# A change to a kernel

A Trainium2 kernel in Tile. Each change is traced through the code before it is run; then its result is given, and at the end why.

## The inputs

From the reference program:

~~~python
D_MODEL = 1024
BATCH = 1
SEQ = 512
DEPTH = 2
DEC_BATCH = 8
DEC_SEQ = 8
PAST_LEN = 4096
PAGE_SIZE = 128
D_MIX = D_MODEL
DN_HEAD_DIM = 128
DN_WIDTH = D_MIX // 2
DN_HEADS = DN_WIDTH // DN_HEAD_DIM
DN_CONV = 4
DN_CHUNK = 64
POOL_WINDOWS = (2, 4, 8, 16)
POOL_GROUPS = len(POOL_WINDOWS)
POOL_WIDTH = D_MIX // 4
POOL_GROUP_DIM = POOL_WIDTH // POOL_GROUPS
POOL_BUF = max(POOL_WINDOWS) - 1
SC_WIDTH = D_MIX - DN_WIDTH - POOL_WIDTH
SC_CONV = 3
D_FF = 2816
FFN_CONV = 3
EPS = 1e-6
SPLITS = (3 * DN_WIDTH, DN_WIDTH, DN_HEADS, DN_HEADS, POOL_WIDTH, SC_WIDTH, SC_WIDTH, SC_WIDTH)
D_IN = sum(SPLITS)
kernel_name = "hybrid_delta_pool_shortconv_decoder_step"
_drawn_inputs = setup_inputs
def setup_inputs(seed: int = 0) -> dict:
    key = jax.random.key(seed)
    ks = iter(jax.random.split(key, 32))
    def nrm(shape, scale=1.0):
        return jax.random.normal(next(ks), shape, jnp.float32) * scale
    dt = jnp.exp(jax.random.uniform(next(ks), (DEPTH, DN_HEADS), jnp.float32,
                                    minval=math.log(1e-3), maxval=math.log(1e-1)))
    return {
        "x_prompt": nrm((BATCH, SEQ, D_MODEL)),
        "x_sample": nrm((DEC_BATCH, DEC_SEQ, D_MODEL)),
        "state_delta": nrm((DEPTH, DEC_BATCH, DN_HEADS, DN_HEAD_DIM, DN_HEAD_DIM), 0.1),
        "state_delta_conv": nrm((DEPTH, DEC_BATCH, DN_CONV - 1, 3 * DN_WIDTH)),
        "state_pool": nrm((DEPTH, DEC_BATCH, POOL_BUF, POOL_WIDTH)),
        "state_sconv": nrm((DEPTH, DEC_BATCH, SC_CONV - 1, SC_WIDTH)),
        "state_ffn_conv": nrm((DEPTH, DEC_BATCH, FFN_CONV - 1, D_FF)),
        "norm_mix": 1.0 + nrm((DEPTH, D_MODEL), 0.05),
        "w_in": nrm((DEPTH, D_MODEL, D_IN), D_MODEL ** -0.5),
        "dn_conv_w": nrm((DEPTH, DN_CONV, 3 * DN_WIDTH), 0.5),
        "dn_a_log": jnp.log(jax.random.uniform(next(ks), (DEPTH, DN_HEADS), jnp.float32, minval=1.0, maxval=16.0)),
        "dn_dt_bias": dt + jnp.log(-jnp.expm1(-dt)),
        "dn_out_norm": 1.0 + nrm((DEPTH, DN_HEAD_DIM), 0.05),
        "pool_w": nrm((DEPTH, POOL_GROUPS, POOL_GROUP_DIM, POOL_GROUP_DIM), POOL_GROUP_DIM ** -0.5),
        "pool_scale": 0.5 + nrm((DEPTH, POOL_WIDTH), 0.1),
        "sconv_w": nrm((DEPTH, SC_CONV, SC_WIDTH), 0.5),
        "w_out": nrm((DEPTH, D_MIX, D_MODEL), D_MIX ** -0.5),
        "norm_ffn": 1.0 + nrm((DEPTH, D_MODEL), 0.05),
        "w_ffn_gate": nrm((DEPTH, D_MODEL, D_FF), D_MODEL ** -0.5),
        "ffn_conv_w": nrm((DEPTH, FFN_CONV, D_FF), 0.5),
        "w_ffn_up": nrm((DEPTH, D_MODEL, D_FF), D_MODEL ** -0.5),
        "w_ffn_down": nrm((DEPTH, D_FF, D_MODEL), D_FF ** -0.5),
        "final_norm": 1.0 + nrm((D_MODEL,), 0.05),
    }
def setup_inputs(seed=0):
    import zlib
    import numpy as np
    out = dict(_drawn_inputs(seed))
    spreads = {}
    factors = {}
    for name, (base, spread) in spreads.items():
        noise = np.random.default_rng([zlib.crc32(name.encode()), seed]).standard_normal(out[name].shape)
        drawn = base * np.exp(spread * noise) if base else spread * noise
        out[name] = __import__('jax').numpy.asarray(drawn.astype(out[name].dtype))
    for name, factor in factors.items():
        out[name] = (out[name] * factor).astype(out[name].dtype)
    return out
~~~

## The kernel

This version passes the check below. Parts that the changes do not touch are left out, as marked.

~~~python
from contextlib import ExitStack
import numpy as np
import concourse.bass as bass
import concourse.tile as tile
from concourse import mybir
F32 = mybir.dt.float32
F32R = mybir.dt.float32r
F16 = mybir.dt.float16
I32 = mybir.dt.int32
AF = mybir.ActivationFunctionType
ALU = mybir.AluOpType
L = 2
D = 1024
KT = D // 128
NP_TOK = 512
SB, ST = 8, 8
NT = NP_TOK + SB * ST
HC = NT // 2
# ... lines 19 to 24 left out
HALVES = ((0, HC), (HC, NT))
# ... lines 26 to 71 left out
class _Weights:
    def __init__(self, nc, pool, order, loads, splits, bufs):
        self.nc, self.pool, self.order = nc, pool, order
        self.loads, self.splits, self.bufs = loads, splits, bufs
        self.raw, self.parts = {}, {}
# ... lines 77 to 81 left out
        self.raw[i] = r
    def _split(self, i):
        nk = self.order[i][1]
        r = self.raw.pop(i)
        hi = self.pool.tile([128, 4, 128], F32R, tag="whi", name=f"whi{i}", bufs=self.bufs)
# ... lines 87 to 95 left out
    def need(self, i):
        n = len(self.order)
        while self.ns < min(n, i + self.splits + 1):
            while self.nl < min(n, self.ns + 1):
                self._load(self.nl)
                self.nl += 1
            self._split(self.ns)
            self.ns += 1
            while self.nl < min(n, self.ns + self.loads):
                self._load(self.nl)
                self.nl += 1
        return self.parts[i]
class _Trunk:
    MG = 2
# ... lines 110 to 115 left out
    def add(self, gen, when=None, tail=False):
        s = dict(gen=gen, when=when, tail=tail, done=False, due=self.t)
        self.streams.append(s)
        return s
    def _advance(self, s):
# ... lines 121 to 124 left out
        try:
            d = next(s["gen"])
# ... lines 127 to 139 left out
    def tick(self):
        for _ in range(self.burst):
# ... lines 142 to 144 left out
    def drain(self, *ss):
        while not all(s["done"] for s in ss):
            assert self._round(lambda s: True)
    def finish(self, s):
        while not s["done"]:
            assert self._advance(s)
    def flush(self):
        while self._round(lambda s: s["tail"]):
            pass
    def psum(self, name="ps"):
        return self.pps.tile([128, 512], F32, tag="ps", name=name, bufs=8)
    def small(self, n, name, bufs=2, dt=F32):
        return self.psm.tile([128, n], dt, tag=f"{name}", name=name, bufs=bufs)
    def c(self, n, p=128, lo=0, hi=None):
        a, b = _C[n]
        return self.const[0:p, a + lo:(b if hi is None else a + hi)]
    def p(self, l, n, lo=0, hi=None):
        a, b = _P[n]
        return self.prm[l][:, a + lo:(b if hi is None else a + hi)]
# ... lines 164 to 171 left out
    def rsqrt(self, v, n, name):
        V = self.nc.vector
        y = self.small(n, name + "_y")
        xh = self.small(n, name + "_xh")
        t = self.small(n, name + "_t")
        V.tensor_scalar(out=y.bitcast(I32), in0=v.bitcast(I32), scalar1=-0.5, scalar2=1597463007.0,
                        op0=ALU.mult, op1=ALU.add)
        V.tensor_scalar(out=xh, in0=v, scalar1=-0.5, scalar2=None, op0=ALU.mult)
        for _ in range(3):
            V.tensor_tensor(out=t, in0=y, in1=y, op=ALU.mult)
            V.tensor_tensor(out=t, in0=t, in1=xh, op=ALU.mult)
            V.scalar_tensor_tensor(out=y, in0=t, scalar=1.5, in1=y, op0=ALU.add, op1=ALU.mult)
        return y
    def mm3(self, out, w, kk, x, k, cols, start, stop):
        hi, lo = w
        xh, xl = x
        a, b = cols
        self.mm(out, hi[:, kk, :], xh[:, k, a:b], start=start, stop=False)
        self.mm(out, hi[:, kk, :], xl[:, k, a:b], start=False, stop=False)
        self.mm(out, lo[:, kk, :], xh[:, k, a:b], start=False, stop=stop)
    def group(self, g, x, evac, between=None):
# ... lines 193 to 200 left out
        ps = {}
# ... lines 202 to 205 left out
        def run(mi, pi, hs):
            w = self.W.need(piece(mi, pi))
            for kk, k in enumerate(ks[pi]):
                for h in hs:
                    self.mm3(get(mi, h)[:, 0:HC], w, kk, x, k, HALVES[h], k == k0, k == k1)
# ... lines 211 to 226 left out
        else:
            for h in (0, 1):
# ... lines 229 to 236 left out
                else:
                    for mi, m in enumerate(ms):
                        for pi in range(np_):
                            run(mi, pi, (h,))
# ... lines 241 to 246 stand in the diff
        if k == 0:
            nc.scalar.activation(out=self.sqacc[:, a:b], in_=xr[:, k, a:b], func=AF.Square)
        else:
            sq = self.pns.tile([128, HC], F32, tag="nsq", name="nsq", bufs=2)
# ... lines 251 to 257 stand in the diff
        ps = self.psum()
        for i, o in enumerate((0, 128, HC - 128)):
            self.mm(ps[:, 2 * i:2 * i + 2], self.sqacc[:, t0 + o:t0 + o + 128], self.c("ones", hi=2))
        v = self.small(3, "nv")
        V.tensor_scalar(out=v, in0=ps[:, 0:6].rearrange("p (a b) -> p a b", b=2)[:, :, 0],
                        scalar1=1.0 / D, scalar2=EPS, op0=ALU.mult, op1=ALU.add)
        r = self.rsqrt(v, 3, "n")
        dg = self.pns.tile([128, HC], F32, tag="ndg", name="ndg", bufs=1)
        for i in range(3):
            w = min(128, HC - 128 * i)
            V.tensor_scalar(out=dg[:, 128 * i:128 * i + w], in0=self.c("ident", lo=128 - w, hi=128),
                            scalar1=r[:, i:i + 1], scalar2=None, op0=ALU.mult)
        yield 2.5
# ... lines 271 to 295 stand in the diff
        n = 1
        for d in shape:
            n *= d
        words = n // 2 if dt == F16 else n
        key = (region, name)
        if key not in self.places:
            spots = []
            for _ in range(bufs):
                for t in range(len(self.regions[region])):
                    if self.used.get((region, t), 0) + words <= self.sizes[region]:
                        o = self.used.get((region, t), 0)
                        self.used[region, t] = o + words
                        spots.append((t, o))
# ... lines 309 to 323 left out
    def temp(self, name="tmp"):
        return self.ptm.tile([128, 711], F32, tag="tmp", name=name, bufs=5)
    def pad(self, name="pad"):
        return self.ptm.tile([128, 603], F32, tag="pad", name=name, bufs=2)
    def sample_view(self, t, pad, n0, n):
        s = pad + NP_TOK
        return t[:, s:s + SB * (pad + ST)].rearrange("p (b e) -> p b e", e=pad + ST)[:, :, n0:n0 + n]
# ... lines 331 to 333 left out
    def put_half(self, t, pad, h, ps, op):
        if h == 0:
            op(t[:, pad:pad + HC], ps[:, 0:HC], (0, HC))
        else:
# ... lines 338 to 343 stand in the diff
        nc.scalar.activation(out=out[:, 0:n], in_=t[:, 0:n], func=AF.Copy, scale=w[:, 0:1])
        yield 0.8
        for i in range(1, pad + 1):
            nc.vector.scalar_tensor_tensor(out=out[:, 0:n], in0=t[:, i:i + n], scalar=w[:, i:i + 1], in1=out[:, 0:n],
                                           op0=ALU.mult, op1=ALU.add)
    def conv_sample(self, t, pad):
        s = NP_TOK + pad
        return t[:, s:s + SB * (pad + ST)].rearrange("p (b e) -> p b e", e=pad + ST)[:, :, 0:ST]
    @staticmethod
    def seq(t, a=NP_TOK, b=NT):
        return t[..., a:b].rearrange("p (b e) -> p b e", e=ST)
    def mixer(self, l, xn, groups):
        nc, V = self.nc, self.nc.vector
        self.l = l
        pm = self.pm
        self.KQ = self.bigtile("KQ", F32)
        self.VZ = self.bigtile("VZ", F32)
        K, Q, Vv, Z = self.KQ[:, 0:4], self.KQ[:, 4:8], self.VZ[:, 0:4], self.VZ[:, 4:8]
        self.K, self.Q, self.V, self.Z = K, Q, Vv, Z
        st = {}
        for n, w in (("conv", (12, SB, 3)), ("pool", (2, SB, 15)), ("sconv", (2, SB, 2))):
            st[n] = pm.tile([128, *w], F32, tag="st" + n, name="st" + n)
            nc.gpsimd.dma_start(out=st[n], in_=self.a["st_" + n][l])
        pst = {n: pm.tile([128, *w], F32, tag="pst" + n, name="pst" + n)
               for n, w in (("conv", (12, 3)), ("pool", (2, 15)), ("sconv", (2, 2)))}
        ready = self.ready = dict(k=False, q=False, v=False, z=False, gates=False, rq=False)
# ... lines 370 to 377 stand in the diff
        def qkv(m, h, ps):
            if h == 0:
# ... lines 380 to 386 stand in the diff
            yield 0.5
            keep("conv", m, t, 3)
            cv = self.temp("cv")
            n = NP_TOK + SB * 11
            yield from self.conv(t, 3, cv, self.p(l, "cw", 4 * m, 4 * m + 4))
            yield 2.2
            th = self.temp("th")
            nc.scalar.activation(out=th[:, 0:n], in_=cv[:, 0:n], func=AF.Tanh, scale=0.5)
            yield 0.8
            dst = (K, Q, Vv)[m // 4][:, m % 4]
            V.scalar_tensor_tensor(out=dst[:, 0:NP_TOK], in0=th[:, 0:NP_TOK], scalar=1.0, in1=cv[:, 0:NP_TOK],
                                   op0=ALU.add, op1=ALU.mult)
            V.scalar_tensor_tensor(out=self.seq(dst), in0=self.conv_sample(th, 3), scalar=1.0,
                                   in1=self.conv_sample(cv, 3), op0=ALU.add, op1=ALU.mult)
            if m < 8:
                yield 1.0
                sq = self.temp("sq")
                nc.scalar.activation(out=sq[:, 0:NT], in_=dst, func=AF.Square)
# ... lines 405 to 408 left out
            elif m == 11:
                ready["v"] = True
                nc.gpsimd.dma_start(out=self.o["p_conv"][l], in_=pst["conv"])
                nc.gpsimd.dma_start(out=self.o["s_conv"][l], in_=st["conv"])
        def zgate(m, h, ps):
# ... lines 414 to 423 stand in the diff
            j = m - 16
            if h == 0:
                self.drain(self.s_v)
# ... lines 427 to 433 stand in the diff
            yield 0.6
            keep("pool", j, e, 15)
            n = 711
            src = e
            for w in ((1,) if j == 0 else (1, 2, 4)):
                s = self.temp(f"ps{w}")
                a = 2 * w - 1
                V.tensor_tensor(out=s[:, a:n], in0=src[:, a:n], in1=src[:, a - w:n - w], op=ALU.add)
                src = s
                yield 0.8
            w = 2 if j == 0 else 8
            t = self.temp("pt")
            V.scalar_tensor_tensor(out=t[:, 15:n], in0=src[:, 15 - w:n - w], scalar=self.c("wsel", lo=j, hi=j + 1),
                                   in1=src[:, 15:n], op0=ALU.mult, op1=ALU.add)
            yield 0.8
            d = self.temp("pd")
            V.scalar_tensor_tensor(out=d[:, 15:n], in0=t[:, 15:n], scalar=self.c("winv", lo=j, hi=j + 1),
                                   in1=e[:, 15:n], op0=ALU.mult, op1=ALU.subtract)
            f = self.small(15, "pf")
            V.tensor_tensor(out=f, in0=t[:, 15:30], in1=self.c("ptab", lo=15 * j, hi=15 * j + 15), op=ALU.mult)
            V.tensor_tensor(out=d[:, 15:30], in0=f, in1=e[:, 15:30], op=ALU.subtract)
# ... lines 455 to 461 left out
        def sconv(m, h, ps):
            j, kind = (m - 18) // 3, (m - 18) % 3
            a, b = HALVES[h]
# ... lines 465 to 471 stand in the diff
                    self.fill_pads(cur["cx"], 2, st["sconv"][:, j])
                t, sx = cur["cx"], cur["sx"]
                def mul(dst, src, cols):
                    y = sx[:, cols[0]:cols[1]]
                    if cols[0] == NP_TOK:
                        y = y.rearrange("p (b e) -> p b e", e=ST)
                    V.tensor_tensor(out=dst, in0=src, in1=y, op=ALU.mult)
                self.put_half(t, 2, h, ps, mul)
                if h == 1:
# ... lines 481 to 487 stand in the diff
            else:
                sc = cur["sc"]
                dst = Vv[:, 2 + j]
                if h == 0:
                    V.tensor_tensor(out=dst[:, 0:HC], in0=ps[:, 0:HC], in1=sc[:, 0:HC], op=ALU.mult)
                else:
                    n = NP_TOK - HC
                    V.tensor_tensor(out=dst[:, HC:NP_TOK], in0=ps[:, 0:n], in1=sc[:, HC:NP_TOK], op=ALU.mult)
# ... lines 496 to 501 stand in the diff
                self.add(zgate(m, h, ps), tail=True)
            elif m < 18:
                pool(m, h, ps)
            else:
                self.add(sconv(m, h, ps), tail=True)
        self.xn = xn
# ... lines 508 to 516 left out
        wraw = pm.tile([128, KT, 8], F32, tag="wab", name="wab")
# ... lines 518 to 520 left out
        for gi, g in enumerate(groups):
            if gi == 0:
                self.group(g, xn, evac, self.boundary)
                self.regions["X"] = [self.px.tile([128, KT * NT], F32, name="vs", tag="x")]
                if l == 0:
                    V.tensor_copy(self.identr, self.c("ident"))
                    for j in range(L):
# ... lines 528 to 537 left out
            else:
                self.group(g, xn, evac)
    def pool_out(self, j, d, h):
        l = self.l
        pw = self.p(l, "pw", 128 * j, 128 * j + 128)
        ps = self.psum()
        if h == 0:
            self.mm(ps[:, 0:HC], pw, d[:, 15:15 + HC])
        else:
            n = NP_TOK - HC
            self.mm(ps[:, 0:n], pw, d[:, 15 + HC:15 + NP_TOK])
            self.mm(ps[:, n:HC], pw, self.sample_view(d, 15, 15, ST))
        a, b = HALVES[h]
        self.nc.scalar.activation(out=self.V[:, j, a:b], in_=ps[:, 0:HC], func=AF.Copy,
                                  scale=self.p(l, "pscale", j, j + 1))
    def sumsq(self, m, sq):
# ... lines 554 to 563 left out
        ps = self.psum()
        for c in range(5):
            a, b = 128 * c, min(NT, 128 * c + 128)
            self.mm(ps[0:b - a, 2 * c:2 * c + 2], sq[:, a:b], self.c("ones", hi=2))
# ... lines 568 to 572 left out
    def gates(self, l):
        nc, V, S = self.nc, self.nc.vector, self.nc.scalar
        pm = self.pm
        w = pm.tile([128, KT, 16], F32R, tag="wabs", name="wabs")
        S.activation(out=w[:, :, 0:8], in_=self.wab, func=AF.Copy)
        V.tensor_tensor(out=w[:, :, 8:16], in0=self.wab, in1=w[:, :, 0:8].bitcast(F32), op=ALU.subtract)
        yield self.lat
        abf = self.temp("abf")
        for a, b in HALVES:
            ps = self.psum()
            for k in range(KT):
# ... lines 584 to 590 stand in the diff
            a, b = 128 * c, min(NT, 128 * c + 128)
            self.mm(ps[0:b - a, 8 * c:8 * c + 8], abf[0:16, a:b], self.c("sel", 16))
        ab = self.small(40, "ab", bufs=1)
        nc.gpsimd.memset(ab, 0.0)
# ... lines 595 to 601 left out
        S.activation(out=ea, in_=self.p(l, "alog"), func=AF.Exp)
        x = self.small(20, "gx", bufs=1)
        V.tensor_tensor(out=x, in0=av, in1=self.p(l, "dtb"), op=ALU.add)
        th = self.small(20, "gth", bufs=1)
        S.activation(out=th, in_=bv, func=AF.Tanh, scale=0.5)
        ax = self.small(20, "gax", bufs=1)
        S.activation(out=ax, in_=x, func=AF.Abs)
        e = self.small(20, "ge", bufs=1)
        S.activation(out=e, in_=ax, func=AF.Exp, scale=-1.0)
        den = self.small(20, "gden", bufs=1)
        V.tensor_scalar(out=den, in0=e, scalar1=2.0, scalar2=None, op0=ALU.add)
        V.reciprocal(out=den, in_=den)
        s = self.small(20, "gs", bufs=1)
        V.tensor_tensor(out=s, in0=e, in1=den, op=ALU.mult)
        w = self.small(20, "gw", bufs=1)
        V.tensor_tensor(out=w, in0=s, in1=s, op=ALU.mult)
        q = self.small(20, "gq", bufs=1)
        V.tensor_scalar(out=q, in0=w, scalar1=1.0 / 17, scalar2=None, op0=ALU.mult)
        for n in (15, 13, 11, 9, 7, 5, 3):
            V.scalar_tensor_tensor(out=q, in0=q, scalar=1.0 / n, in1=w, op0=ALU.add, op1=ALU.mult)
        V.scalar_tensor_tensor(out=q, in0=q, scalar=1.0, in1=s, op0=ALU.add, op1=ALU.mult)
        V.tensor_scalar(out=x, in0=x, scalar1=0.0, scalar2=None, op0=ALU.max)
        V.scalar_tensor_tensor(out=x, in0=q, scalar=2.0, in1=x, op0=ALU.mult, op1=ALU.add)
        g = self.small(20, "g", bufs=1)
        V.scalar_tensor_tensor(out=g, in0=x, scalar=-1.0, in1=ea, op0=ALU.mult, op1=ALU.mult)
        self.beta = self.small(20, "beta", bufs=1)
        V.tensor_scalar(out=self.beta, in0=th, scalar1=0.5, scalar2=0.5, op0=ALU.mult, op1=ALU.add)
        yield self.lat
        ps = self.psum()
# ... lines 631 to 640 left out
        S.activation(out=self.egc, in_=self.gc, func=AF.Exp)
    def knorm(self, l):
        nc, V = self.nc, self.nc.vector
        self.c1 = self.small(20, "c1", bufs=1)
        V.tensor_scalar(out=self.c1, in0=self.beta, scalar1=0.5, scalar2=None, op0=ALU.mult)
        self.c2 = self.small(20, "c2", bufs=1)
        V.scalar_tensor_tensor(out=self.c2, in0=self.beta, scalar=-1.0, in1=self.egc, op0=ALU.mult, op1=ALU.mult)
        v = self.small(20, "kv", bufs=1)
        V.tensor_scalar(out=v, in0=self.ssk, scalar1=4.0 * EPS, scalar2=None, op0=ALU.add)
        r = self.rsqrt(v, 20, "kr")
        yield self.lat
        for h in range(NH):
# ... lines 653 to 656 left out
            nc.tensor.transpose(p1[:, 0:64], r[0:64, 16 + h:17 + h].to_broadcast([64, 128]), self.c("ident", 64, hi=64))
            self.t += 0.55
            k = self.K[:, h]
            V.tensor_tensor(out=k[:, 0:NP_TOK], in0=k[:, 0:NP_TOK], in1=p0, op=ALU.mult)
            V.tensor_tensor(out=k[:, NP_TOK:NT], in0=k[:, NP_TOK:NT], in1=p1[:, 0:64], op=ALU.mult)
# ... lines 662 to 664 left out
        V = self.nc.vector
        v = self.small(20, "qv", bufs=1)
        V.tensor_scalar(out=v, in0=self.ssq, scalar1=4.0 * EPS, scalar2=None, op0=ALU.add)
        r = self.rsqrt(v, 20, "qr")
        self.rq = self.small(20, "rq", bufs=1)
        V.tensor_scalar(out=self.rq, in0=r, scalar1=128.0 ** -0.5, scalar2=None, op0=ALU.mult)
        self.rq2 = self.small(20, "rq2", bufs=1)
        V.scalar_tensor_tensor(out=self.rq2, in0=self.rq, scalar=1.0 / 128, in1=self.rq, op0=ALU.mult, op1=ALU.mult)
        return
        yield
    def tri(self, l, pr, par, chunks):
        nc, V, S = self.nc, self.nc.vector, self.nc.scalar
# ... lines 677 to 679 left out
        for c in chunks:
# ... lines 681 to 687 left out
            idn = self.c("ident", n, hi=n)
# ... lines 689 to 800 left out
    def vtrans(self, l):
        nc = self.nc
        for c in (4, 0, 1, 2, 3):
# ... lines 804 to 809 left out
            for h in range(NH):
                nc.scalar.activation(out=vc[0:n, h], in_=ps[0:n, 128 * h:128 * h + 128], func=AF.Copy,
                                     scale=self.c1[0:n, 4 * c + h:4 * c + h + 1])
            self.vc[c] = vc
            yield self.lat
    def outnorm(self, l, c, hs, ov, junk):
        nc, V, S, T = self.nc, self.nc.vector, self.nc.scalar, self.nc.tensor
# ... lines 817 to 827 left out
        V.tensor_tensor(out=v, in0=ms, in1=self.rq2[:, r:r + nh], op=ALU.mult)
        V.tensor_scalar(out=v, in0=v, scalar1=EPS, scalar2=None, op0=ALU.add)
        f = self.rsqrt(v, nh, nm)
        V.tensor_tensor(out=f, in0=f, in1=self.rq[:, r:r + nh], op=ALU.mult)
        V.tensor_tensor(out=ov[0:n], in0=ov[0:n], in1=f[0:n].unsqueeze(2).to_broadcast([n, nh, 128]), op=ALU.mult)
# ... lines 833 to 835 left out
        ps = self.psum()[:, 0:nh * n].rearrange("p (h i) -> p h i", i=n)
# ... lines 837 to 839 left out
        V.scalar_tensor_tensor(out=z, in0=ps, scalar=self.onorm[l], in1=z, op0=ALU.mult, op1=ALU.mult)
    def delta(self, l):
        nc, V, S, T = self.nc, self.nc.vector, self.nc.scalar, self.nc.tensor
        ident = self.c("ident")
        def tl(name, bufs=1):
# ... lines 845 to 848 left out
        for c in range(4):
# ... lines 850 to 898 left out
            self.s_out.append(s)
            yield 1.6
    def sample(self, l):
        nc, V, S, T = self.nc, self.nc.vector, self.nc.scalar, self.nc.tensor
        pm = self.pm
        n = SB * ST
# ... lines 905 to 909 left out
        def tl(name, bufs=1):
            return self.carve(name, (1, 128), F32, bufs, "S")[0:n]
# ... lines 912 to 929 left out
        for h in range(NH):
# ... lines 931 to 935 left out
            pv = ps[:, 0:128].rearrange("p (e b t) -> p e b t", e=2, t=ST)
            kq = self.KQ.rearrange("p (e h) t -> p e h t", e=2)[:, :, h, NP_TOK:NT]
            for b in range(SB):
                self.mm(pv[:, :, b, :], st[h][:, b], kq[:, :, ST * b:ST * b + ST])
            self.t += 1.4
            T.transpose(ps[0:n, 384:512], self.K[:, h, NP_TOK:NT], ident)
            kd = tl("skd", 2)
            S.activation(out=kd[:, 0], in_=ps[0:n, 384:512], func=AF.Copy,
                         scale=ek[0:n, 2 * SB + h % 2:2 * SB + h % 2 + 1])
            sk = self.carve("sk", (2, n), region="S")
            S.activation(out=sk, in_=ps[:, 0:128].rearrange("p (e t) -> p e t", e=2), func=AF.Copy)
# ... lines 947 to 952 left out
            S.activation(out=ov[:, 0], in_=ps[0:n, 256:384], func=AF.Copy, scale=self.egc[0:n, r:r + 1])
# ... lines 954 to 956 left out
            S.activation(out=vp[:, 0], in_=ps[0:n, 0:128], func=AF.Copy)
# ... lines 958 to 960 left out
            self.s_out.append(self.add(self.outnorm(l, 4, [h], ov, rh)))
            self.s_out.append(self.add(update(h, st[h], kd, vp)))
# ... lines 963 to 969 left out
    def plan(self):
        a = self.a
        MG = self.MG
        k8 = [[0, 1, 2, 3], [4, 5, 6, 7]]
        phases, order = [], []
        def phase(name, l, ap, groups):
            out = []
            for ms, ks, mode in groups:
                out.append(dict(ms=ms, ks=ks, mode=mode, piece0=len(order)))
                mp = [(m, p) for m in ms for p in range(len(ks))] if mode in ("normal", "splitm") else \
                    [(m, p) for p in range(len(ks)) for m in ms]
                for m, p in mp:
                    order.append((ap(m, ks[p]), len(ks[p])))
            phases.append((name, l, out))
        for l in range(L):
# ... lines 985 to 990 left out
            for g, (j0, j1) in enumerate(FGS):
                ms = list(range(2 * j0, 2 * j1))
                first = [(ms[0:MG], k8, "split")] if g == 0 else [([m], k8, "normal") for m in ms[0:MG]]
                phase(f"gu{g}", l, lambda m, ks: a["w_gu"][l, m][:, ks[0]:ks[-1] + 1, :],
                      first + [([m], k8, "normal") for m in ms[MG:]])
# ... lines 996 to 1001 left out
                phase(f"dn{g}", l, lambda m, ks, j=j0: a["w_dn"][l, m][:, j + ks[0]:j + ks[-1] + 1, :], gr)
        self.phases = phases
        return order
# ... lines 1005 to 1011 stand in the diff
        E = ctx.enter_context
        self.pc = E(tc.tile_pool(name="const", bufs=1))
        self.psm = E(tc.tile_pool(name="small", bufs=2))
        self.pw = E(tc.tile_pool(name="w", bufs=2))
        self.pns = E(tc.tile_pool(name="norm", bufs=2))
        self.pbig = E(tc.tile_pool(name="big", bufs=4))
        self.px = E(tc.tile_pool(name="x", bufs=1))
        self.pm = E(tc.tile_pool(name="mix", bufs=1))
        self.ptm = E(tc.tile_pool(name="temp", bufs=2))
        self.pps = E(tc.tile_pool(name="psum", bufs=8, space=bass.MemoryType.PSUM))
        dram = E(tc.tile_pool(name="spill", bufs=1, space=bass.MemoryType.DRAM))
# ... lines 1023 to 1028 stand in the diff
        def residual():
            return self.px.tile([128, KT, NT], F32, name="xr", tag="x")
        pool = self.pm
        xr = residual()
        self.const = self.pc.tile([128, NCONST], F32, name="consts")
        self.prm = [self.pc.tile([128, NPARAM], F32, name=f"prm{l}") for l in range(L)]
        c0 = _C["tu"][0]
        nc.scalar.dma_start(out=self.const[:, 0:c0], in_=a["consts"][:, 0:c0])
        for h, (t0, t1) in enumerate(HALVES):
            for k in range(0, KT, 2):
                (nc.sync if k % 4 else nc.scalar).dma_start(
                    out=xr[:, k:k + 2, t0:t1], in_=a["x"][k:k + 2, :, t0:t1].rearrange("k p t -> p k t"))
        self.W.prefetch()
# ... lines 1042 to 1054 stand in the diff
        ph = iter(self.phases)
        for l in range(L):
            name, _, groups = next(ph)
            self.regions["M"] = [self.px.tile([128, KT * NT], F32, name=f"m{j}", tag=t) for j, t in enumerate(("hh", "hl"))]
            self.regions["S"] = [self.pm.tile([128, self.sizes["S"]], F32, name="ms", tag="ms")]
            self.mixer(l, xn, groups)
            oh, ol = self.bigtile("oh"), self.bigtile("ol")
            def split(k):
                src = self.VZ[:, k - 4 if k >= 4 else k + 4]
                S.activation(out=oh[:, k], in_=src, func=AF.Copy)
                V.tensor_tensor(out=ol[:, k], in0=src, in1=oh[:, k].bitcast(F32), op=ALU.subtract)
# ... lines 1066 to 1069 left out
            def between(pi):
                if pi == 1:
                    self.flush()
                    while any(not s["done"] for s in self.s_out):
# ... lines 1074 to 1076 left out
                    scope["xr"] = residual()
                    for k in range(KT):
                        nc.gpsimd.dma_start(out=scope["xr"][:, k, :], in_=xsrc[k])
            xn = (None, None)
            box = {}
            def evac_out(m, h, ps):
                self.add(out_tail(m, h, ps), tail=True)
            def out_tail(m, h, ps):
                xr = scope["xr"]
# ... lines 1086 to 1097 stand in the diff
            xr = scope["xr"]
            xn = box["xn"]
            stf = pool.tile([128, FT, SB, 2], F32, name="stf", tag="stf")
            nc.gpsimd.dma_start(out=stf, in_=a["st_ffn"][l])
            pstf = pool.tile([128, FT, 2], F32, name="pstf", tag="pstf")
            hh = self.px.tile([128, FM, NT], F32R, name="hh", tag="hh")
            hl = self.px.tile([128, FM, NT], F32R, name="hl", tag="hl")
            cur = {}
            nf = NP_TOK + SB * 10
            def evac_gu(m, h, ps):
                j, up = m // 2, m % 2
                if not up:
                    if h == 0:
# ... lines 1111 to 1117 stand in the diff
                    self.add(up_tail(j, h, ps), lambda: (j, "s") in cur, tail=True)
            def gate_tail(j, t):
                yield 0.6
                nc.gpsimd.tensor_copy(pstf[:, j, :], t[:, NP_TOK:NP_TOK + 2])
                nc.gpsimd.tensor_copy(stf[:, j], self.sample_view(t, 2, ST, 2))
                cv = self.temp("gcv")
                yield from self.conv(t, 2, cv, self.p(l, "fw", 3 * j, 3 * j + 3))
                yield 1.6
                th = self.temp("gth")
                S.activation(out=th[:, 0:nf], in_=cv[:, 0:nf], func=AF.Tanh, scale=0.5)
# ... lines 1128 to 1147 stand in the diff
                    V.tensor_tensor(out=hl[:, jj], in0=p[:, 0:NT], in1=hh[:, jj].bitcast(F32), op=ALU.subtract)
            last_g = len(FGS) - 1
            def dn_tail(g, m, h, ps):
                c0, c1 = HALVES[h]
                V.scalar_tensor_tensor(out=xr[:, m, c0:c1], in0=ps[:, 0:HC], scalar=0.5, in1=xr[:, m, c0:c1],
                                       op0=ALU.mult, op1=ALU.add)
                if g < last_g:
                    return
# ... lines 1156 to 1172 stand in the diff
                    self.group(gr, xn, evac_gu, self.boundary if g == 0 and gi == 0 else None)
                if g == last_g:
                    nc.gpsimd.dma_start(out=self.o["p_ffn"][l], in_=pstf)
                    nc.gpsimd.dma_start(out=self.o["s_ffn"][l], in_=stf)
                _, _, groups = next(ph)
# ... lines 1178 to 1181 left out
            if l + 1 < L:
                xn = box["xn"]
                xsrc = spill
            else:
                self.drain(*self.s_norm)
# ... lines 1187 to 1189 left out
_OUTS = [("y", (KT, 128, NT)), ("p_delta", (L, 128, NH, 128)), ("p_conv", (L, 128, 12, 3)), ("p_pool", (L, 128, 2, 15)),
         ("p_sconv", (L, 128, 2, 2)), ("p_ffn", (L, 128, FT, 2)), ("s_delta", (L, NH, 128, SB, 128)),
         ("s_conv", (L, 128, 12, SB, 3)), ("s_pool", (L, 128, 2, SB, 15)), ("s_sconv", (L, 128, 2, SB, 2)),
         ("s_ffn", (L, 128, FT, SB, 2))]
def _pack(i):
    i = {k: np.asarray(v) for k, v in i.items()}
    a = {}
    x = np.concatenate([i["x_prompt"].reshape(NP_TOK, D), i["x_sample"].reshape(SB * ST, D)])
    a["x"] = x.T.reshape(KT, 128, NT)
# ... lines 1199 to 1204 left out
    sx, sb, sc = (w[:, :, 2312 + 256 * j:2568 + 256 * j] for j in range(3))
    s = [t[:, :, 128 * j:128 * j + 128] for j in range(2) for t in (sx, sc, sb)]
    a["w_in"] = tiles(np.concatenate([k, q, v, z, pin] + s, axis=2))
    a["w_ab"] = ab.reshape(L, KT, 128, 8).transpose(0, 2, 1, 3)
    a["w_out"] = tiles(i["w_out"])
    g, u = tiles(i["w_ffn_gate"]), tiles(i["w_ffn_up"])
    a["w_gu"] = np.stack([g, u], axis=2).reshape(L, 2 * FT, 128, KT, 128)
# ... lines 1212 to 1216 left out
    sd = i["state_delta_conv"].reshape(L, SB, 3, 3, 512)[:, :, :, kqv].reshape(L, SB, 3, 1536)
# ... lines 1218 to 1222 left out
    p = np.zeros((L, 128, NPARAM), np.float32)
    def put(n, v):
        p[:, :, _P[n][0]:_P[n][1]] = v
    def cols(t):
        return t.reshape(L, -1, 128).transpose(0, 2, 1)
# ... lines 1228 to 1230 left out
    put("gmix", cols(i["norm_mix"]))
    put("gffn", cols(i["norm_ffn"]))
    put("gfin", np.broadcast_to(i["final_norm"].reshape(8, 128).T, (L, 128, 8)))
    put("cw", taps(i["dn_conv_w"].reshape(L, 4, 3, 512)[:, :, kqv].reshape(L, 4, 1536)))
    put("alog", np.broadcast_to(np.tile(i["dn_a_log"], (1, 5))[:, None, :], (L, 128, 20)))
    put("dtb", np.broadcast_to(np.tile(i["dn_dt_bias"], (1, 5))[:, None, :], (L, 128, 20)))
    put("onorm", i["dn_out_norm"][:, :, None])
    put("pscale", cols(i["pool_scale"]))
    put("sw", taps(i["sconv_w"]))
    put("fw", taps(i["ffn_conv_w"]))
    bd = np.zeros((L, 128, 2, 128), np.float32)
# ... lines 1242 to 1244 left out
    put("pw", bd.reshape(L, 128, 256))
# ... lines 1246 to 1248 left out
def _unpack(r):
    y = r["y"].reshape(D, NT).T
# ... lines 1251 to 1256 left out
    def conv(t):
        t = feat(t)
        return t.reshape(t.shape[:3] + (3, 512))[:, :, :, kqv].reshape(t.shape)
    outs = (y[:NP_TOK].reshape(1, NP_TOK, D), y[NP_TOK:].reshape(SB, ST, D),
            r["p_delta"].transpose(0, 2, 1, 3)[:, None], conv(r["p_conv"]), feat(r["p_pool"]), feat(r["p_sconv"]),
            feat(r["p_ffn"]), r["s_delta"].transpose(0, 3, 1, 2, 4), conv(r["s_conv"]), feat(r["s_pool"]),
            feat(r["s_sconv"]), feat(r["s_ffn"]))
    return tuple(np.ascontiguousarray(t) for t in outs)
def kernel(**inputs):
    import concourse.bacc as bacc
    from concourse.bass_utils import run_bass_kernel_spmd
# ... lines 1268 to 1277 left out
    return _unpack({n: np.asarray(res[f"out_{n}_dram"]) for n, _ in _OUTS})
~~~

## The check

Each version is built for the chip and then run in the instruction-level simulator with its race detector on. The run must end, and the outputs must be finite and agree with the reference within bounds. A version can fail by a data race, a semaphore race, a deadlock, NaN or inf, wrong values, a read of memory that it has not written, or a refusal by the build. The simulator fills memory that was never written with NaN and refuses most reads of bytes that still belong to an earlier tile. Tile gives a tile its slot at its first write; tiles of one tag take their slots in the order in which the code first writes them, while other ready work may be reordered; a deadlock over slots is found when the kernel is built.

## Change 1, to the kernel above

~~~diff
--- before.py
+++ after.py
@@ -241,6 +241,13 @@
                         evac(m, h, ps[mi, h])
                 if between:
                     between(h + 2)
+    def raw(self, xr, g, k, h, dst):
+        a, b = HALVES[h]
+        hi = dst[0][:, k, a:b]
+        self.nc.scalar.activation(out=hi, in_=xr[:, k, a:b], func=AF.Copy, scale=g[:, k:k + 1])
+        yield 0.4
+        self.nc.vector.scalar_tensor_tensor(out=dst[1][:, k, a:b], in0=xr[:, k, a:b], scalar=g[:, k:k + 1],
+                                            in1=hi.bitcast(F32), op0=ALU.mult, op1=ALU.subtract)
     def square(self, xr, k, h):
         a, b = HALVES[h]
         nc = self.nc
@@ -251,7 +258,7 @@
             nc.scalar.activation(out=sq, in_=xr[:, k, a:b], func=AF.Square)
             yield 0.7
             nc.vector.tensor_tensor(out=self.sqacc[:, a:b], in0=self.sqacc[:, a:b], in1=sq, op=ALU.add)
-    def norm(self, xr, g, h, dst, out=None):
+    def norm(self, h, xr=None, g=None, out=None):
         nc, V = self.nc, self.nc.vector
         yield 0.6
         t0 = HALVES[h][0]
@@ -271,25 +278,16 @@
         R = self.psum()
         self.mm(R[:, 0:HC], self.c("ones", hi=1).to_broadcast([128, 128]), dg)
         a, b = HALVES[h]
-        pend = []
-        def low():
-            k, xn = pend.pop(0)
-            V.tensor_tensor(out=dst[1][:, k, a:b], in0=xn, in1=dst[0][:, k, a:b].bitcast(F32), op=ALU.subtract)
+        if out is None:
+            nc.scalar.activation(out=self.R[:, a:b], in_=R[:, 0:HC], func=AF.Copy)
+            return
         yield 0.3
         for k in range(KT):
-            xn = self.pns.tile([128, HC], F32, tag="nx", name="nx", bufs=3)
-            V.scalar_tensor_tensor(out=xn, in0=xr[:, k, a:b], scalar=g[:, k:k + 1], in1=R[:, 0:HC],
+            y = self.temp("y")
+            V.scalar_tensor_tensor(out=y[:, 0:HC], in0=xr[:, k, a:b], scalar=g[:, k:k + 1], in1=R[:, 0:HC],
                                    op0=ALU.mult, op1=ALU.mult)
-            if out is not None:
-                nc.gpsimd.dma_start(out=out[k, :, a:b], in_=xn)
-            else:
-                nc.scalar.activation(out=dst[0][:, k, a:b], in_=xn, func=AF.Copy)
-                pend.append((k, xn))
-            if len(pend) > 1 or (pend and k == KT - 1):
-                low()
+            nc.sync.dma_start(out=out[k, :, a:b], in_=y[:, 0:HC])
             yield 0.4
-        while pend:
-            low()
     def bigtile(self, name, dt=F32R):
         return self.pbig.tile([128, KT, NT], dt, tag="big", name=name, bufs=4)
     def carve(self, name, shape, dt=F32, bufs=1, region="M"):
@@ -338,6 +336,11 @@
             n = NP_TOK - HC
             op(t[:, pad + HC:pad + NP_TOK], ps[:, 0:n], (HC, NP_TOK))
             op(self.sample_view(t, pad, pad, ST), ps[:, n:HC].rearrange("p (b e) -> p b e", e=ST), (NP_TOK, NT))
+    def scaled(self, dst, src, cols):
+        r = self.R[:, cols[0]:cols[1]]
+        if cols[0] == NP_TOK:
+            r = self.seq(self.R)
+        self.nc.vector.tensor_tensor(out=dst, in0=src, in1=r, op=ALU.mult)
     def conv(self, t, pad, out, w):
         nc = self.nc
         n = NP_TOK + SB * (pad + ST)
@@ -370,8 +373,6 @@
         self.ssk, self.ssq = None, None
         cur = {}
         done = {"kq": 0}
-        def copy(dst, src, _):
-            nc.scalar.activation(out=dst, in_=src, func=AF.Copy)
         def keep(name, j, t, pad):
             nc.gpsimd.tensor_copy(pst[name][:, j, :], t[:, NP_TOK:NP_TOK + pad])
             nc.gpsimd.tensor_copy(st[name][:, j], self.sample_view(t, pad, ST, pad))
@@ -380,7 +381,7 @@
                 cur["t", m] = self.pad("pad")
                 self.fill_pads(cur["t", m], 3, st["conv"][:, m])
             t = cur["t", m]
-            self.put_half(t, 3, h, ps, copy)
+            self.put_half(t, 3, h, ps, self.scaled)
             if h == 1:
                 self.add(qkv_tail(m, t), tail=True)
         def qkv_tail(m, t):
@@ -414,10 +415,12 @@
             j = m - 12
             a, b = HALVES[h]
             th = self.temp("zth")
-            nc.scalar.activation(out=th[:, 0:HC], in_=ps[:, 0:HC], func=AF.Tanh, scale=0.5)
+            z = Z[:, j, a:b]
+            self.scaled(z, ps[:, 0:HC], (a, b))
             yield 0.6
-            V.scalar_tensor_tensor(out=Z[:, j, a:b], in0=th[:, 0:HC], scalar=1.0, in1=ps[:, 0:HC],
-                                   op0=ALU.add, op1=ALU.mult)
+            nc.scalar.activation(out=th[:, 0:HC], in_=z, func=AF.Tanh, scale=0.5)
+            yield 0.6
+            V.scalar_tensor_tensor(out=z, in0=th[:, 0:HC], scalar=1.0, in1=z, op0=ALU.add, op1=ALU.mult)
             if j == 3 and h == 1:
                 ready["z"] = True
         def pool(m, h, ps):
@@ -427,7 +430,7 @@
                 cur["p"] = self.temp("pe")
                 self.fill_pads(cur["p"], 15, st["pool"][:, j])
             e = cur["p"]
-            self.put_half(e, 15, h, ps, copy)
+            self.put_half(e, 15, h, ps, self.scaled)
             if h == 1:
                 self.add(pool_tail(j, e), tail=True)
         def pool_tail(j, e):
@@ -465,7 +468,9 @@
             if kind == 0:
                 if h == 0:
                     cur["sx"] = self.temp("sx")
-                nc.scalar.activation(out=cur["sx"][:, a:b], in_=ps[:, 0:HC], func=AF.Copy)
+                t = cur["sx"][:, a:b]
+                self.scaled(t, ps[:, 0:HC], (a, b))
+                V.tensor_tensor(out=t, in0=t, in1=self.R[:, a:b], op=ALU.mult)
             elif kind == 1:
                 if h == 0:
                     cur["cx"] = self.pad("cx")
@@ -481,7 +486,11 @@
                     yield 1.0
                     keep("sconv", j, t, 2)
                     cur["sc"] = self.temp("sc")
-                    yield from self.conv(t, 2, cur["sc"], self.p(l, "sw", 3 * j, 3 * j + 3))
+                    sc = cur["sc"]
+                    yield from self.conv(t, 2, sc, self.p(l, "sw", 3 * j, 3 * j + 3))
+                    V.tensor_tensor(out=sc[:, 0:NP_TOK], in0=sc[:, 0:NP_TOK], in1=self.R[:, 0:NP_TOK], op=ALU.mult)
+                    V.tensor_tensor(out=self.conv_sample(sc, 2), in0=self.conv_sample(sc, 2), in1=self.seq(self.R),
+                                    op=ALU.mult)
                     if j == 1:
                         nc.gpsimd.dma_start(out=self.o["p_sconv"][l], in_=pst["sconv"])
                         nc.gpsimd.dma_start(out=self.o["s_sconv"][l], in_=st["sconv"])
@@ -496,6 +505,7 @@
                     V.tensor_tensor(out=self.seq(dst), in0=ps[:, n:HC].rearrange("p (b e) -> p b e", e=ST),
                                     in1=self.conv_sample(sc, 2), op=ALU.mult)
         def evac(m, h, ps):
+            self.finish(self.s_norm[h])
             if m < 12:
                 qkv(m, h, ps)
             elif m < 16:
@@ -584,7 +594,7 @@
                 for x in self.xn:
                     self.mm(ps[0:16, 0:HC], w[:, k, :], x[:, k, a:b], start=k == 0 and x is self.xn[0],
                             stop=k == KT - 1 and x is self.xn[1])
-            S.activation(out=abf[0:16, a:b], in_=ps[0:16, 0:HC], func=AF.Copy)
+            V.tensor_tensor(out=abf[0:16, a:b], in0=ps[0:16, 0:HC], in1=self.R[0:16, a:b], op=ALU.mult)
             yield self.lat
         ps = self.psum()
         for c in range(5):
@@ -1005,7 +1015,8 @@
     def boundary(self, h):
         if h in (0, 1):
             self.flush()
-            self.finish(self.s_norm[h])
+            if self.s_raw:
+                self.finish(self.s_raw.pop(0))
     def build(self):
         nc, tc, ctx, a = self.nc, self.tc, self.ctx, self.a
         V, S = nc.vector, nc.scalar
@@ -1023,6 +1034,7 @@
         spill = dram.tile([KT, 128, NT], F32, name="spill")
         E(tc.manual_schedule())
         self.W = _Weights(nc, self.pw, self.plan(), 2, 2, 2 * self.MG + 2)
+        self.R = self.pns.tile([128, NT], F32, name="rn", tag="rn", bufs=1)
         self.sqacc = self.pns.tile([128, NT], F32, name="sqacc", tag="sqacc", bufs=1)
         self.places, self.used, self.regions = {}, {}, {}
         self.sizes = dict(M=KT * NT, X=KT * NT, S=1152)
@@ -1042,13 +1054,17 @@
         nc.scalar.dma_start(out=self.prm[0], in_=a["params"][0])
         nc.scalar.dma_start(out=self.const[:, c0:], in_=a["consts"][:, c0:])
         nc.scalar.dma_start(out=self.prm[1], in_=a["params"][1])
-        self.s_norm = []
         xn = (self.bigtile("xh"), self.bigtile("xl"))
-        for h in (0, 1):
+        def start(h):
             for k in range(KT):
-                for _ in self.square(xr, k, h):
-                    pass
-            self.s_norm.append(self.add(self.norm(xr, self.p(0, "gmix"), h, xn)))
+                yield from self.raw(xr, self.p(0, "gmix"), k, h, xn)
+        def first(h):
+            for k in range(KT):
+                yield from self.square(xr, k, h)
+            yield from self.norm(h)
+        self.W.need(0)
+        self.s_raw = [self.add(start(h)) for h in (0, 1)]
+        self.s_norm = [self.add(first(h)) for h in (0, 1)]
         self.identr = self.pc.tile([128, 128], F16, name="identr")
         self.onorm = [self.pc.tile([128, 1], F32, name=f"onorm{l}") for l in range(L)]
         xsrc = a["x"]
@@ -1086,12 +1102,14 @@
                 c0, c1 = HALVES[h]
                 V.tensor_tensor(out=xr[:, m, c0:c1], in0=xr[:, m, c0:c1], in1=ps[:, 0:HC], op=ALU.add)
                 yield 0.6
+                if m == 0 and h == 0:
+                    box["xn"] = (self.bigtile("fh"), self.bigtile("fl"))
+                yield from self.raw(xr, self.p(l, "gffn"), m, h, box["xn"])
                 yield from self.square(xr, m, h)
                 if m == 7:
                     if h == 0:
-                        box["xn"] = (self.bigtile("fh"), self.bigtile("fl"))
                         self.s_norm = [None, None]
-                    self.s_norm[h] = self.add(self.norm(xr, self.p(l, "gffn"), h, box["xn"]))
+                    self.s_norm[h] = self.add(self.norm(h))
             _, _, groups = next(ph)
             for gi, g in enumerate(groups):
                 self.group(g, (oh, ol), evac_out, between if gi == 0 else None)
@@ -1111,7 +1129,8 @@
                         cur[j, "t"] = self.pad("gpad")
                         self.fill_pads(cur[j, "t"], 2, stf[:, j])
                     t = cur[j, "t"]
-                    self.put_half(t, 2, h, ps, lambda d, s, _: S.activation(out=d, in_=s, func=AF.Copy))
+                    self.finish(self.s_norm[h])
+                    self.put_half(t, 2, h, ps, self.scaled)
                     if h == 1:
                         self.add(gate_tail(j, t), tail=True)
                 else:
@@ -1128,20 +1147,18 @@
                 yield 0.8
                 V.scalar_tensor_tensor(out=cv[:, 0:nf], in0=th[:, 0:nf], scalar=1.0, in1=cv[:, 0:nf],
                                        op0=ALU.add, op1=ALU.mult)
-                cur[j, "s"] = cv
+                V.tensor_tensor(out=th[:, 0:NP_TOK], in0=cv[:, 0:NP_TOK], in1=self.R[:, 0:NP_TOK], op=ALU.mult)
+                V.tensor_tensor(out=self.seq(th), in0=self.conv_sample(cv, 2), in1=self.seq(self.R), op=ALU.mult)
+                cur[j, "s"] = th
             def up_tail(j, h, ps):
                 s = cur[j, "s"]
                 jj = j - [f[0] for f in FGS if f[0] <= j][-1]
                 if h == 0:
                     cur[j, "p"] = self.temp("gp")
                 p = cur[j, "p"]
-                if h == 0:
-                    V.tensor_tensor(out=p[:, 0:HC], in0=ps[:, 0:HC], in1=s[:, 0:HC], op=ALU.mult)
-                else:
-                    n = NP_TOK - HC
-                    V.tensor_tensor(out=p[:, HC:NP_TOK], in0=ps[:, 0:n], in1=s[:, HC:NP_TOK], op=ALU.mult)
-                    V.tensor_tensor(out=self.seq(p), in0=ps[:, n:HC].rearrange("p (b e) -> p b e", e=ST),
-                                    in1=self.conv_sample(s, 2), op=ALU.mult)
+                a, b = HALVES[h]
+                V.tensor_tensor(out=p[:, a:b], in0=ps[:, 0:HC], in1=s[:, a:b], op=ALU.mult)
+                if h == 1:
                     yield 0.8
                     S.activation(out=hh[:, jj], in_=p[:, 0:NT], func=AF.Copy)
                     yield 0.8
@@ -1156,17 +1173,16 @@
                 if l + 1 < L and h == 1:
                     nc.gpsimd.dma_start(out=spill[m], in_=xr[:, m, :])
                 yield 0.6
+                if l + 1 < L:
+                    if m == 0 and h == 0:
+                        box["xn"] = (self.bigtile("xh"), self.bigtile("xl"))
+                    yield from self.raw(xr, self.p(l + 1, "gmix"), m, h, box["xn"])
                 yield from self.square(xr, m, h)
                 if m == 7:
                     if h == 0:
                         self.s_norm = [None, None]
-                        if l + 1 < L:
-                            box["xn"] = (self.bigtile("xh"), self.bigtile("xl"))
-                    if l + 1 < L:
-                        gen = self.norm(xr, self.p(l + 1, "gmix"), h, box["xn"])
-                    else:
-                        gen = self.norm(xr, self.p(0, "gfin"), h, None, self.o["y"])
-                    self.s_norm[h] = self.add(gen)
+                    self.s_norm[h] = self.add(self.norm(h) if l + 1 < L else
+                                              self.norm(h, xr, self.p(0, "gfin"), self.o["y"]))
             for g in range(len(FGS)):
                 _, _, groups = next(ph)
                 for gi, gr in enumerate(groups):
~~~

### Trace

1. Hunks in order.
- `raw` added: ScalarE writes `dst[0][:, k, a:b]` = `xr*g`, VectorE writes the low part `dst[1]`.
- `norm` signature becomes `(h, xr, g, out)`.
- `norm` tail: without `out`, copies PSUM `R[:, 0:HC]` into `self.R[:, a:b]`; with `out`, uses `self.temp("y")` (tag `tmp`, 5 slots) and `nc.sync`; tag `nx` goes.
- `scaled` added: `dst = src * self.R`.
- `copy` removed; `qkv` and `pool` evacuate through `scaled`.
- `zgate`: `Z` written from PSUM times `R`, then tanh, then in place.
- `sconv` kind 0: `sx` times `R` twice; kind 1: `sc` times `R` after `conv`.
- `evac` starts with `finish(s_norm[h])`.
- `gates`: `abf` = PSUM times `self.R[0:16]`.
- `boundary` finishes `s_raw` instead of `s_norm`.
- `self.R` is a new [128, 576] fp32 tile, tag `rn`.
- `start`, `first`, `W.need(0)`, `s_raw`, `s_norm` at build start.
- `out_tail`, `dn_tail`: big tiles named at `m == 0`, `raw` per `m`.
- `evac_gu`, `gate_tail`, `up_tail`: `R` applied; `s` is now `th` in compact layout.

2. Algebra. NT = 576, HC = 288. The matmul is linear per token column, so `W^T(x*g*r) = r * W^T(x*g)`, and PSUM `R` holds `r` on all 128 partitions. Is each product scaled the right number of times?
- q, k, v, z, pool, gate, `ab`: once, before any nonlinearity or convolution.
- `_pack` orders `(sx, sc, sb)`. Kind 1 multiplies raw `ps` by `sx`, which needs `r*r`; kind 0 supplies both. The state kept by `keep("sconv", ...)` comes from `t`, already fully scaled.
- Kind 2 multiplies raw `ps` by `sc`, which needs one `r`; the two added lines supply it after `conv`.
- Up projection: raw `ps` times `s`, and `s` carries one `r` from `gate_tail`.
Every count matches.

3. Layouts. `scaled` with cols (0, 288) and (288, 512) slices `R` to match; with `cols[0] == 512` it uses `seq(self.R)`, shape [128, 8, 8], matching `sample_view(t, pad, pad, ST)`. `zgate` and `sx` pass (288, 576): compact, 288 wide, like `ps[:, 0:HC]`. In `sconv`, `conv_sample(sc, 2)` starts at 514, row length 10, and ends at 594 = `n` of `conv`, all written. In `gate_tail`, `th[:, 0:512]` and `seq(th)` = 512:576 are written from `cv`, so `s[:, 288:576]` is compact and defined. Shapes agree.

4. Who writes `self.R` first? `first(h)` ends in `norm(h)`, whose ScalarE copy writes half `h`. `evac` runs `finish(self.s_norm[h])` before any reader. `gate_tail`, `sconv` kind 1 at `h == 1` read both halves; the `h == 0` evacuation of the same `m` came earlier and finished half 0. `gates` reads both halves; the line that adds it is left out; lines 528 to 537 lie after `group` for `gi == 0`, which evacuates both halves. Once traced in this order, Tile orders ScalarE's write against VectorE's reads.

5. Can `self.R` be overwritten while mixer readers are still untraced? The next write is `norm(h)` added at `m == 7` of `out_tail`. `between(1)` calls `flush()` before the first `evac_out`, which ends the tail streams. For the FFN, `norm` follows `dn_tail` at `g == last_g`, `m == 7`; the down matmuls consume `hh`, `hl`, which `up_tail` writes after `gate_tail` has set `cur[j, "s"]`. The readers precede the overwrite.

6. Stale `s_norm` in `evac_gu`? `out_tail` is a tail stream. `boundary(0)` flushes, so `out_tail(7, 0)` has set `s_norm = [None, None]` and filled entry 0. If `out_tail(7, 1)` was already added, the same flush fills entry 1; otherwise it cannot exist, since the `w_out` groups end before `gu0` starts. Both entries are real streams before the first `finish`. The same holds for layer 1's `evac` after `dn_tail`, through `boundary` at `gi == 0`.

7. Are `raw` writes traced before the matmuls read them? Layer 0: `boundary(0)` pops and finishes `start(0)`, `boundary(1)` `start(1)`. Later `s_raw` is empty, and `flush()` drains the tails that contain `raw`. `xn = box["xn"]` is read after the group loop: the name is set at `out_tail(0, 0)` after one `yield 0.6`, long before seven more `m` pass, provided `tick` advances tails; `_round` is left out. Layer 1 has a fresh `box = {}`, so no old pair is picked up.

8. Interleaved streams. `square` uses `sqacc[:, a:b]`, halves separate, but `norm` reads `sqacc[:, t0+o : t0+o+128]` with o = 0, 128, 160: at most `t0+288`, inside its half. `ndg` has one slot and `first(0)`, `first(1)` run together: `dg0` is written, then a yield, then `dg1` may be written before the matmul on `dg0` is traced. Under `manual_schedule`, `dg1`'s VectorE write waits for the TensorE matmul that reads `dg0`. That matmul needs `dg0` and a free `ps` slot, but TensorE meets `norm(1)`'s three sum matmuls first; they need `sqacc` half 1, traced before `dg1` on VectorE, and a free `ps` slot. No cycle unless a weight matmul between them waits on VectorE work behind `dg1`, such as a weight split. The round order is left out. The earlier code also added both norms back to back.

9. Tag `big`, 4 slots. Layer 0: `xh`, `xl`, `KQ`, `VZ` fill them. `oh`, `ol` take the slots of `xh`, `xl`. `fh`, `fl` are now first written at `out_tail(0, 0)` and need `KQ`, `VZ` released. Last readers: `delta`, `sample`, `outnorm`, `split`. All eight `k` of `oh`, `ol` feed the matmuls for `m = 0` before its evacuation, so every `split` is traced, and `between(1)` loops until `s_out` is done. The slots free without waiting on later work. At `dn_tail(last_g, 0, 0)` `oh`, `ol` are dead, so `xh`, `xl` fit.

10. Tag `tmp`, 5 slots. `gate_tail` earlier held `cv` until `up_tail`; now `th` is held and `cv` is freed: the count is unchanged. `zth` is first written one yield later. The final `y` tiles rotate over 5 slots, 16 uses, each freed by its DMA on `nc.sync`.

11. PSUM pressure. `zgate` frees `ps` earlier. `finish(s_norm[h])` inside `evac` needs two `ps` tiles while the group holds at most 2 x 2 = 4, of 8.

12. Legality. Each new VectorE op has at most one PSUM tensor input, which the Trainium skill, PSUM — Partial Sum Buffer, sets as the limit. Two-SBUF-input ops start at partition 0. `raw` writes F32R from ScalarE and VectorE as the removed lines did, with a [128, 1] fp32 scale. The `y` store is fp32 to fp32, no cast, so the sync queue serves.

13. Space. Added `rn` 2304 B; removed `nx` 3 x 1152 = 3456 B. Net lower.

14. Precision. The hi/lo split of `x*g` is relative, so the unnormalised scale costs nothing material.

15. Weighing. No certain fault was found. The riskiest new access is the read of `self.R` in `scaled`, closed by `self.finish(self.s_norm[h])`. A slot cycle over `ndg` or `big` stays possible on unseen ordering. The forecast is a pass.

Verdict before the run: it passes the check (chance of passing: 77 in 100).

### Result

The version passed the check.

## Why change 1 passed

A near version read memory that it had not written, or went out of bounds:

~~~text
RuntimeError: Attempt to read data for sbuf tensor xh_109 (id: 14) accessed memory that's uninitialized
~~~

From that version to this one:

~~~diff
--- before.py
+++ after.py
@@ -1016,4 +1016,6 @@
         if h in (0, 1):
             self.flush()
+            if self.s_raw:
+                self.finish(self.s_raw.pop(0))
     def build(self):
         nc, tc, ctx, a = self.nc, self.tc, self.ctx, self.a
@@ -1057,9 +1059,11 @@
             for k in range(KT):
                 yield from self.raw(xr, self.p(0, "gmix"), k, h, xn)
+        def first(h):
             for k in range(KT):
                 yield from self.square(xr, k, h)
             yield from self.norm(h)
         self.W.need(0)
-        self.s_norm = [self.add(start(h)) for h in (0, 1)]
+        self.s_raw = [self.add(start(h)) for h in (0, 1)]
+        self.s_norm = [self.add(first(h)) for h in (0, 1)]
         self.identr = self.pc.tile([128, 128], F16, name="identr")
         self.onorm = [self.pc.tile([128, 1], F32, name=f"onorm{l}") for l in range(L)]
~~~

The change moves the normalisation after the matmuls, so in layer 0 `raw` alone writes `xh` and `xl`. The rule comes from the code and the check: order follows the traced access history, so the writes of the bytes that a read takes must be traced before that read. `self.add` only queues a generator, and `start(h)` is added without `tail=True`, so `flush()`, which advances only `s["tail"]` streams, does not run it. The line `self.finish(self.s_raw.pop(0))` in `boundary` traces all 8 `raw` calls of the half before the group's `mm3` reads `xh[:, k, a:b]`; the lines of `group` that call `boundary` with 0 and 1 are left out, and the pass bears this order out. In the kernel before the change, `self.finish(self.s_norm[h])` in `boundary` gave that protection, because `norm` then wrote `xh`.

The near version had one stream per half, held in `s_norm`, and its `boundary` only flushed. The finish of `s_norm[h]` sits in `evac`, after the matmuls. The message, an uninitialised read of `xh_109`, fits this. It does not name the instruction; the reader is likely an `mm3` of the first group. Later `raw` calls sit inside `out_tail` and `dn_tail`; `out_tail` is a tail stream that `flush()` drains, while the line adding `dn_tail` is left out. Neither version was run on a chip.

The trace in hindsight. The forecast was right. Step 7 decided it, naming `boundary` finishing `start(0)` and `start(1)` before the matmuls; step 15 ranked the `self.R` read riskiest instead. Step 3 is false in one number: `n` of `conv` is 512 + 8 x 10 = 592, not 594. The slice in `conv_sample(sc, 2)` ends at 594, but only the first 8 columns of each row of 10 are used, so the last column touched is 591 and the conclusion that all are written holds. Steps resting on left-out lines: 4 (where `gates` is added), 5 and 6 (when `group` calls `between`, and `dn_tail` being a tail), 7 (when `group` calls `boundary`, and `_round`), 8 (`_round`), 9 (last readers in `delta` and `sample`), 11 (the group's hold of 4 `ps` tiles). The build and run settle the doubts of steps 15 and 7: no slot cycle over `ndg` or `big`, and `box["xn"]` was set when read.

To carry over. When a change moves the writes of a matmul input into a different deferred generator, check that those writes are traced before the first matmul that reads them, for instance by a `finish` or `flush` which actually selects that stream, not only before the evacuation.
